# A change to a kernel

A Trainium2 kernel in raw Bass. Each change is traced through the code before it is run; then its result is given, and at the end why.

## The inputs

From the reference program:

~~~python
D_MODEL = 1024
BATCH = 1
SEQ = 256
DEPTH = 2
GDN_HEADS = 4
GDN_DK = 128
GDN_DV = 128
CONV_WIDTH = 4
GDN_CHUNK = 64
ATT_HEADS = 4
ATT_DH = 128
IDX_HEADS = 4
IDX_DH = 64
TOPK_MAX = 256
Q_BLOCK = 128
GLA_HEADS = 4
GLA_DK = D_MODEL // 2 // GLA_HEADS
GLA_DV = D_MODEL // GLA_HEADS
GLA_RANK = 16
GLA_TAU = 16.0
GLA_CHUNK = 64
N_GROUPS = 4
EXPERTS_PER_GROUP = 8
N_EXPERTS = N_GROUPS * EXPERTS_PER_GROUP
TOP_K_EXPERTS = 2
D_EXPERT = 512
MOE_BLOCK = 128
ROPE_THETA = 10000.0
EPS = 1e-6
GDN_QK = GDN_HEADS * GDN_DK
GDN_V = GDN_HEADS * GDN_DV
ATT_W = ATT_HEADS * ATT_DH
EVEN_SPLITS = [GDN_QK, GDN_QK, GDN_V, GDN_V, GDN_HEADS, GDN_HEADS,
               ATT_W, ATT_W, ATT_W, IDX_HEADS * IDX_DH, IDX_DH, IDX_HEADS]
EVEN_IN = int(sum(EVEN_SPLITS))
EVEN_MIX = GDN_V + ATT_W
ODD_SPLITS = [GLA_HEADS * GLA_DK, GLA_HEADS * GLA_DK, GLA_HEADS * GLA_DV,
              GLA_HEADS * GLA_DV, GLA_RANK]
ODD_IN = int(sum(ODD_SPLITS))
ODD_MIX = GLA_HEADS * GLA_DV
def setup_inputs(seed=0):
    out = dict(first_inputs(seed))
    for name, value in second_inputs(seed + 1).items():
        if name != "x":
            out[name + "_2"] = value
    return out
def setup_inputs(seed=0):
    import zlib
    import numpy as np
    out = dict(_drawn_inputs(seed))
    spreads = {}
    factors = {'norm_mix': 3.481,
     'norm_ffn': 2.97,
     'gdn_dt_bias': 8.0,
     'gdn_out_norm': 7.42,
     'gla_b_gate2': 4.635,
     'gla_out_norm': 8.0,
     'router_group_b': 8.0,
     'router_exp_b': 6.865,
     'hawk_norm_2': 6.181,
     'hawk_gate_a_b_2': 8.0,
     'hawk_gate_x_b_2': 8.0,
     'hawk_mem_norm_2': 8.0,
     'nsa_norm_2': 8.0,
     'nsa_pe_k_2': 8.0,
     'nsa_pe_v_2': 12.903,
     'nsa_mem_norm_2': 8.0,
     'final_norm_2': 7.961}
    for name, (base, spread) in spreads.items():
        noise = np.random.default_rng([zlib.crc32(name.encode()), seed]).standard_normal(out[name].shape)
        drawn = base * np.exp(spread * noise) if base else spread * noise
        out[name] = jnp.asarray(drawn.astype(out[name].dtype))
    for name, factor in factors.items():
        out[name] = (out[name] * factor).astype(out[name].dtype)
    return out
~~~

## The kernel

This version passes the check below. Parts that the changes do not touch are left out, as marked.

~~~python
from contextlib import ExitStack
import numpy as np
import concourse.bass as bass
from concourse import mybir
F32 = mybir.dt.float32
I32 = mybir.dt.int32
U32 = mybir.dt.uint32
ALU = mybir.AluOpType
ACT = mybir.ActivationFunctionType
AX = mybir.AxisListType
P = 128
T = 256
TT = T // P
D = 1024
KD = D // P
# ... lines 16 to 25 left out
EXPERTS = 32
GROUPS = 4
PER_GROUP = EXPERTS // GROUPS
# ... lines 29 to 35 stand in the diff
SLOPES_NSA = np.exp2(-8.0 * np.arange(1, 17) / 16).astype(np.float32)
DIL = ((128, 1), (512, 4), (2048, 16))
NSA_H = 16
HD = 64
CMP_BLOCK = 32
# ... lines 41 to 44 left out
C_IDENT = 0
# ... lines 46 to 51 left out
C_IOTA = C_CAUSAL + TT * T
C_INV = C_IOTA + EXPERTS
C_GRP = C_INV + 64 + 32
C_HEAD = C_GRP + EXPERTS
C_ANY = C_HEAD + 8
# ... lines 57 to 63 stand in the diff
def constants():
    a = np.zeros((P, C_END), np.float32)
    r, c = np.arange(P)[:, None], np.arange(P)[None, :]
# ... lines 67 to 73 left out
    d = np.zeros((P, CD_END), np.float32)
    for t in range(TT):
# ... lines 76 to 80 left out
        for n, ok in enumerate(kinds):
            d[:, (n * TT + t) * T:(n * TT + t + 1) * T] = np.where(ok, dist, FAR)
        end = np.arange(NCMP)[None, :] * CMP_STRIDE + CMP_BLOCK - 1
        cd = (i - end).astype(np.float32)
        a[:, C_ANY + t] = (cd >= 0).any(axis=1)
        far = np.where(cd >= 0, cd, FAR).astype(np.float32)
        for h in range(NSA_H):
            at = CD_CMP + ((h % 2) * TT + t) * 128 + (h // 2) * 16
            d[:, at:at + NCMP] = SLOPES_NSA[h] * far
            d[:, at + NCMP] = SLOPES_NSA[h] * np.float32(FAR)
            if t == TT - 1:
                d[:, CD_NSA + h * T:CD_NSA + (h + 1) * T] = SLOPES_NSA[h] * np.where(dist >= 0, dist, FAR).astype(np.float32)
# ... lines 93 to 101 stand in the diff
        a[:, at:at + dim // 2] = 1.0 / (np.float32(ROPE_THETA) ** (np.arange(0, dim, 2, dtype=np.float32) / np.float32(dim)))
    return a, d
class Signal:
    def __init__(self, sem):
        self.sem, self.n, self.start = sem, 0, 0
# ... lines 107 to 109 left out
    def at(self, k):
        return self.start + k
# ... lines 112 to 138 left out
def program(nc, A, consts, dists, out, last_stage=None):
    with ExitStack() as ctx, ExitStack() as end:
        names = {}
        def sb(stack, name, shape, dt=F32):
            names[name] = names.get(name, 0) + 1
            return stack.enter_context(nc.sbuf_tensor(name if names[name] == 1 else f"{name}_{names[name]}", shape, dt))
        def sem(name):
            return ctx.enter_context(nc.semaphore(name))
# ... lines 147 to 150 left out
        kc = sb(ctx, "kc", [P, C_END])
# ... lines 152 to 157 left out
        bank = [ctx.enter_context(nc.psum_tensor(f"bank{i}", [P, 512], F32)) for i in range(8)]
        expert_out = nc.dram_tensor("expert_out", (EXPERTS * CAP, D), F32, kind="Internal").ap()
        gate_rows = nc.dram_tensor("gate_rows", (2, EXPERTS, T), F32, kind="Internal").ap()
        ident = kc[:, C_IDENT:C_IDENT + P]
        ones = kc[:, C_ONES:C_ONES + P]
        triu = kc[:, C_TRIU:C_TRIU + P]
        def level(n):
            return kc[:, C_LEVEL + n * P:C_LEVEL + (n + 1) * P]
        far_pairs = kc[:, C_FAR:C_FAR + P]
        causal = kc[:, C_CAUSAL:C_CAUSAL + TT * T].rearrange("p (t s) -> p t s", t=TT)
        iota = kc[:, C_IOTA:C_IOTA + EXPERTS]
# ... lines 169 to 174 stand in the diff
            at, rows = where[name]
            return table[:, at + k0:at + (rows if n is None else k0 + n)]
# ... lines 177 to 248 left out
        for half in range(2):
# ... lines 250 to 263 left out
        for half in range(2):
# ... lines 265 to 309 left out
        gates = [memory_kv, sb(st_first, "gates1", [P, 2, D])]
# ... lines 311 to 335 left out
                xn = sb(st, "xn", [P, TT, D])
# ... lines 337 to 487 left out
        def norm_stage(src, gain, shift, dst, load=None, xn=None):
# ... lines 489 to 491 left out
                    xn = sb(st, "xn", [P, TT, D])
# ... lines 493 to 622 left out
        def to_tokens(dst, at=0, n=512, scale=1.0, src_at=0):
            return lambda pair: [(dst[:, t, at:at + n], pair[t][:, src_at:src_at + n], scale) for t in range(TT)]
        def to_channels(dst, m0, scale=1.0):
# ... lines 626 to 648 left out
                        xn = sb(st, "xn", [P, TT, D])
# ... lines 650 to 1126 left out
        def delta_rule(mixed, conv, za, gates, rn):
            U = TT * H
            with ExitStack() as st:
# ... lines 1130 to 1278 left out
                with ExitStack() as st_o:
# ... lines 1280 to 1296 left out
                    with Stage(whole, met) as block:
# ... lines 1298 to 1326 left out
                        def _(dve):
# ... lines 1328 to 1359 left out
                            for u in range(U):
                                cols = slice((u % H) * P, (u % H + 1) * P)
# ... lines 1362 to 1374 left out
        def routing_stage(layer, st, gate_free, routes, parts, gate_halves, mem, plainT):
            gains, slots, row, most, spot, late_w, rows = routes
# ... lines 1377 to 1380 left out
            index = sb(st, "index", [P, TT, 2, 8], U32)
# ... lines 1382 to 1389 left out
            spotf = sb(st, "spot_number", [P, EXPERTS])
            empty = sb(st, "spot_empty", [P, EXPERTS])
# ... lines 1392 to 1397 left out
            with Stage(whole, met) as block:
# ... lines 1399 to 1421 left out
                def _(pe):
# ... lines 1423 to 1438 left out
                    def sum_gate(j):
# ... lines 1440 to 1443 left out
                        nc.tensor.matmul(dst, ident, gate_halves[j], start=False, stop=True).then_inc(picked.up(), 1)
# ... lines 1445 to 1465 left out
                def _(dve):
# ... lines 1467 to 1509 left out
                    nc.vector.scalar_tensor_tensor(gains[:, :, :], indexf[:, :, 1, 0:2], float(EXPERTS - 2), stat[:, :, 5:7], ALU.is_lt, ALU.mult)\
# ... lines 1511 to 1519 left out
                    nc.vector.tensor_reduce(mostf[:, :], bank[5][:, TT * EXPERTS:(TT + 1) * EXPERTS], AX.X, ALU.max)
                    nc.vector.scalar_tensor_tensor(place[:, :, :], iota.unsqueeze(1).to_broadcast([P, TT, EXPERTS]), float(CAP), placed,
# ... lines 1522 to 1529 stand in the diff
                    dve.wait_ge(vector_steps.sem, vector_steps.n)
                    nc.vector.tensor_tensor(spot[:, :], spotf[:, :], empty[:, :], ALU.add)
# ... lines 1532 to 1540 left out
                    nc.vector.tensor_copy(rows[:, :], bank[6][0:EXPERTS, 0:T]).then_inc(rows_ready.up(), 1)
# ... lines 1542 to 1544 left out
        def experts_stage(layer, gates, xn, gain, shift, parts, gate_halves, taken, mem, final_row, final_row_in, next_gain, next_shift):
            c0 = first[f"experts{layer}"]
            PAIRS = EXPERTS // 2
            def layer_signal(name):
                return signal(f"{name}{layer}")
            with ExitStack() as st:
# ... lines 1551 to 1556 left out
                rows = sb(st, "weight_rows", [EXPERTS, T])
                hid_free = layer_signal("hidden_free")
                after_pair = memory_at[layer]
                bounds = sorted(after_pair)
                plainT, lastT = (taken[:, t, :, :].rearrange("p n d -> p (n d)").rearrange("p (k t) -> p k t", t=T) for t in range(TT))
                scaledT = {"hawk": mem[:, :, :].rearrange("p t d -> p (t d)").rearrange("p (k t) -> p k t", t=T), "nsa": lastT} if mem is not None else {}
# ... lines 1563 to 1569 stand in the diff
                gate_in = [layer_signal(f"gate{q}_in_") for q in range(2)]
                silu_done, gated_done = layer_signal("silu_done"), layer_signal("gated_done")
# ... lines 1572 to 1584 stand in the diff
                total_sums, roots, unused = sums[:, 0:2, :], sums[:, 2:4, :], sums[:, 4, 0:1]
                turned_rows = [taken[:, t, 1, :] for t in range(TT)]
                unscaled_rows = [taken[:, t, 0, :] if layer else x[:, t, :] for t in range(TT)]
                x_added, row_scaled, squared = signal("x_added"), signal("keys_scaled"), signal("heads_squared")
# ... lines 1589 to 1603 stand in the diff
                def chunk_of(e, part):
                    return c0 + 3 * e + part + sum(e >= 2 * pair for pair in bounds)
                def spans(first_pair, last_pair):
                    edges = [first_pair, *bounds, last_pair]
                    return list(zip(edges[:-1], edges[1:]))
                def weights(pair, q):
                    return [slot(chunk_of(2 * pair + q, part)) for part in range(3)]
                def weights_in(pe, pair, i, q, part):
                    c = chunk_of(2 * pair + q, part)
                    pe.wait_ge(landed[c % RING].sem, landed_at[c] - 16 * pair + 16 * i)
                for e in range(EXPERTS):
                    for part in range(3):
                        signalled, n = frees_from[part]
                        freed[chunk_of(e, part)] = (signalled.sem, n(e))
# ... lines 1618 to 1621 left out
                values_ready, memory_kept, memory_scaled = signal("memory_values_ready"), signal("memory_kept"), signal("memory_scaled")
                def memory_products(pe, pair, value_bank, key_bank):
# ... lines 1624 to 1628 left out
                    if n:
                        pe.wait_ge(memory_kept.sem, memory_kept.at(2 * n))
# ... lines 1631 to 1644 left out
                def keep_memory(act, pair, value_bank, key_bank):
                    n, name = bounds.index(pair), after_pair[pair]
                    act.wait_ge(values_ready.sem, values_ready.at(n + 1))
                    nc.scalar.copy(memory_v[name].rearrange("p t d -> p (t d)"), value_bank[:, :]).then_inc(memory_kept.sem, 1)
                    act.wait_ge(chunk_used.sem, used0 + n + 1)
                    nc.scalar.copy(memory_kT[name].rearrange("p m t -> p (m t)"), key_bank[:, :]).then_inc(memory_kept.sem, 1)
                def turned_bank(k):
                    return bank[k // 2][:, (k % 2) * T:(k % 2 + 1) * T]
                def norm_vector(dve):
# ... lines 1654 to 1662 left out
                    nc.vector.tensor_scalar(sums[:, 0, :], sums[:, 0, :], EPS * D, None, ALU.add).then_inc(squares.up(), 1)
# ... lines 1664 to 1681 left out
                def norm_scalar(act):
# ... lines 1683 to 1690 left out
                    nc.scalar.activation(roots[:, 0:1 + layer, :], total_sums[:, 0:1 + layer, :], ACT.Sqrt, scale=1.0 / D).then_inc(root.up(), 1)
# ... lines 1692 to 1699 left out
                with Stage(whole, met) as block:
# ... lines 1701 to 1704 left out
                    def _(pool):
                        pool.wait_ge(met.sem, start)
                        fullest = pool.value_load(most[0:1, 0:1], min_val=0, max_val=T)
                        with pool.If(fullest > CAP):
                            for q in range(2):
                                pool.dma_start(gate_b[:, q, :], gate_rows[layer, q].partition_broadcast(P)).then_inc(gate_in[q].up(16), 16)
                            flat_rows = gate_rows[layer].rearrange("e t -> (e t)")
                            with pool.Fori(0, PAIRS - 1) as i:
                                for q in range(2):
                                    e = 2 * i + q
                                    pool.wait_ge(hid_free.sem, hid_free.start + 2 + FT * (e + 1))
                                    pool.dma_start(gate_b[:, q, :], flat_rows[bass.ds((e + 2) * T, T)].partition_broadcast(P))\
# ... lines 1717 to 1727 stand in the diff
                                for n in range(2):
                                    pool.indirect_dma_start(taken[:, t, n, :], None, expert_out,
                                                            bass.IndirectOffsetOnAxis(ap=row[:, t, n:n + 1], axis=0)).then_inc(taken_in[t].sem, 16)
                    @block.tensor
# ... lines 1732 to 1803 stand in the diff
                            two_experts(0, 0, True)
# ... lines 1805 to 1811 stand in the diff
                            add_late(1)
                        with pe.Else():
                            pe.wait_ge(zeroed.sem, 1)
# ... lines 1815 to 1817 left out
                            def all_tokens(pair, i):
                                for q in range(2):
                                    e = 2 * i + q
                                    w1, w3, w2 = weights(pair, q)
                                    for part in range(2):
                                        weights_in(pe, pair, i, q, part)
                                    for f in range(FT):
                                        pe.wait_ge(hid_free.sem, hid_free.start + FT * e + f + 1)
# ... lines 1826 to 1829 left out
                                        last.then_inc(hid_ready.sem, 1)
                                    weights_in(pe, pair, i, q, 2)
                                    for f in range(FT):
                                        pe.wait_ge(hid_free.sem, hid_free.start + 2 + FT * e + f + 1)
                                        for t in range(TT):
                                            for half in range(2):
                                                last = nc.tensor.matmul(y[t][half][:, :], hid[:, f, t * P:(t + 1) * P],
                                                                        w2[:, f, half * 512:(half + 1) * 512], start=False, stop=False,
                                                                        skip_group_check=True)
                                    last.then_inc(y_done.sem, 1)
                            for a, b in spans(0, PAIRS):
                                if a in after_pair:
                                    memory_products(pe, a, bank[0], bank[1])
                                    pe.wait_ge(memory_kept.sem, memory_kept.at(2 * bounds.index(a) + 2))
# ... lines 1844 to 1848 left out
                            last.then_inc(summed.sem, 1)
                            pe.wait_ge(sum_steps.sem, 2 * TT)
# ... lines 1851 to 1855 left out
                    def _(act):
# ... lines 1857 to 1859 left out
                        with act.If(fullest > CAP):
                            act.wait_ge(signals["gate_rows_stored"].sem, signals["gate_rows_stored"].n)
                            def all_tokens(i):
                                for q in range(2):
                                    for f in range(FT):
                                        u = FT * (2 * i + q) + f
                                        act.wait_ge(hid_ready.sem, hid_ready.start + u + 1)
                                        act.wait_ge(hid_free.sem, hid_free.start + u + 1)
                                        nc.scalar.activation(act_h[:, f % 2, :], bank[f % 2][:, 0:T], ACT.Silu).then_inc(silu_done.sem, 1)
# ... lines 1869 to 1873 left out
                                with act.Fori(a, b) as i:
                                    all_tokens(i)
# ... lines 1876 to 1895 stand in the diff
                            for a, b in spans(1, PAIRS - 1):
                                if a in after_pair:
# ... lines 1898 to 1908 stand in the diff
                    def _(dve):
                        fullest = dve.value_load(most[0:1, 0:1], min_val=0, max_val=T)
                        with dve.If(fullest > CAP):
                            nc.vector.memset(zero[:, :], 0.0).then_inc(zeroed.sem, 1)
                            with dve.Fori(0, PAIRS) as i:
                                for q in range(2):
                                    dve.wait_ge(gate_in[q].sem, 16 * (i + 1))
                                    for f in range(FT):
                                        u = FT * (2 * i + q) + f
                                        dve.wait_ge(hid_ready.sem, hid_ready.start + u + 1)
                                        nc.vector.tensor_tensor(gated[:, f % 2, :], bank[2 + f % 2][:, 0:T], gate_b[:, q, :], ALU.mult)\
                                            .then_inc(gated_done.sem, 1)
                                        dve.wait_ge(gated_done.sem, u + 1)
                                        dve.wait_ge(silu_done.sem, u + 1)
                                        nc.vector.tensor_tensor(hid[:, f, :], gated[:, f % 2, :], act_h[:, f % 2, :], ALU.mult).then_inc(hid_free.sem, 1)
                            dve.wait_ge(summed.sem, 1)
                            for t in range(TT):
                                for half in range(2):
                                    cols = slice(half * 512, (half + 1) * 512)
                                    nc.vector.tensor_tensor(taken[:, t, 0, cols], y[t][half][:, :], gates[:, 1, cols], ALU.mult).then_inc(sum_steps.up(), 1)
                            dve.wait_ge(sum_steps.sem, sum_steps.n)
                            nc.vector.tensor_tensor(x[:, :, :], x[:, :, :], taken[:, :, 0, :], ALU.add).then_inc(x_added.sem, TT)
                        with dve.Else():
                            def find_members(e, q):
                                shape = [P, TT, CAP]
# ... lines 1934 to 1944 stand in the diff
                            def add_rows(t):
                                dve.wait_ge(taken_in[t].sem, 16 * 2)
                                for n in range(2):
                                    nc.vector.scalar_tensor_tensor(x[:, t, :], taken[:, t, n, :], gains[:, t, n:n + 1], x[:, t, :],
                                                                   ALU.mult, ALU.add).then_inc(merge_steps.up(), 1)
                                    dve.wait_ge(merge_steps.sem, merge_steps.n)
                            def two_experts(i, peeled, closing=False):
                                for q in range(2):
                                    e = 2 * i + q
                                    if closing and q == 0:
                                        dve.wait_ge(member_ready.sem, EXPERTS)
                                        for late_q in range(2):
# ... lines 1957 to 1977 stand in the diff
                            find_members(1, 1)
                            own_tokens(0, 0)
                            dve.wait_ge(gate_ready.sem, 1)
                            two_experts(0, True)
                            with dve.Fori(1, PAIRS - 1) as i:
# ... lines 1983 to 1992 stand in the diff
        def gla_mixer(mixed):
            DV = D // H
# ... lines 1995 to 1998 left out
            sums = gates[0][:, :, :].rearrange("p a (b n) -> p a b n", b=2)
            with ExitStack() as st:
                qT = sb(st, "gla_qT", [P, H, T])
                kT = sb(st, "gla_kT", [P, H, T])
                v = sb(st, "gla_v", [P, TT, D])
# ... lines 2004 to 2020 left out
                gate_ready, row_in, squared = signal("silu_gate_ready"), signal("gain_row_in"), signal("heads_squared")
# ... lines 2022 to 2025 left out
                def live(a, n, second):
                    s = 1 << n
                    cols = slice(s, 2 * s) if second else slice(0, s)
                    return a[:, :, :].rearrange("p h (m s) -> p (h m) s", s=2 * s)[:, :, cols]
                with Stage(whole, met) as block:
# ... lines 2031 to 2034 left out
                    def _(pe):
                        def channels(j, m0, m1):
# ... lines 2037 to 2039 left out
                            for m in range(m0, m1):
                                rows = min(P, n - m * P)
# ... lines 2042 to 2053 left out
                        def scores(n):
                            pe.wait_ge(scaled.sem, scaled.at(n + 1))
                            qn, kn = qs[n % 2], ks[n % 2]
                            if n < SMALL:
# ... lines 2058 to 2060 left out
                                for u in range(2 * H):
                                    cols = slice((u // H) * P, (u // H + 1) * P)
                                    last = nc.tensor.matmul(bank[b0 + u // H][:, (u % H) * P:(u % H + 1) * P], kn[:, u % H, cols], qn[:, u % H, cols],
                                                            start=True, stop=True)
                            elif n < LEVELS:
# ... lines 2066 to 2068 left out
                                for u in range(2 * H):
                                    for j0 in range(0, P, 2 * s):
                                        rows = max(s, 32)
# ... lines 2072 to 2097 left out
                        for u in range(2 * H):
                            cols = slice((u // H) * P, (u // H + 1) * P)
# ... lines 2100 to 2320 left out
                                    nc.vector.tensor_tensor(stat[:, w % 3, 0:m, 2], stat[:, w % 3, 0:m, 2], units[w]["gates"],
                                                            ALU.mult).then_inc(vector_steps.up(), 1)
# ... lines 2323 to 2479 left out
        def hawk_layer():
            G = len(DIL)
# ... lines 2482 to 2529 left out
        def nsa_layer():
            G = 2
# ... lines 2532 to 2731 left out
                                step(nc.vector.tensor_tensor(w, w, units[u]["gates"], ALU.mult))
# ... lines 2733 to 2803 left out
        def compress(rows, w2k, w2v, cmp_kT, cmp_v):
# ... lines 2805 to 2807 left out
            G, STEPS = 2, CMP_BLOCK // 2
# ... lines 2809 to 2910 left out
~~~

## The check

Each version is built for the chip and then run in the instruction-level simulator with its race detector on. The run must end, and the outputs must be finite and agree with the reference within bounds. A version can fail by a data race, a semaphore race, a deadlock, NaN or inf, wrong values, a read of memory that it has not written, or a refusal by the build. The simulator fills memory that was never written with NaN and refuses most reads of bytes that still belong to an earlier tile. The race detector takes semaphore waits and drains, with what follows from them, as order. Queue order serves between TensorE's matmuls and transposes, except in the row-tile case below; on another engine it does not order a compute instruction's write after an earlier compute instruction's read, whatever the distance. It also counts as data races, when nothing orders them, two engines on one PSUM bank and 32-partition quadrant, reads included; two matmuls from different row tiles of one tiling mode into one bank and quadrant; and two Pool instructions in which different Q7 cores both read or both write the same 16 partitions, the cores being counted from each operand's start partition. A wait on an engine's compute instruction covers its earlier compute instructions. Most reads of SBUF or PSUM bytes last written under another tensor's name are refused, padding included.

## Change 1, to the kernel above

~~~diff
--- before.py
+++ after.py
@@ -29,7 +29,8 @@
 FE = 512
 FT = FE // P
 LEVELS = 7
-CAP = 64
+CAP = 32
+NQ = P // CAP
 GLA_TAU = 16.0
 ROPE_THETA = 10000.0
 SLOPES_DIL = np.exp2(-8.0 * np.arange(1, 13) / 12).astype(np.float32)
@@ -57,7 +58,8 @@
 C_SLOT = C_ANY + TT
 C_FAR = C_SLOT + CAP
 C_SPOT = C_FAR + P
-C_END = C_SPOT + 2
+C_FOLD = C_SPOT + 2
+C_END = C_FOLD + CAP
 CD_NSA = 3 * TT * T
 CD_CMP = CD_NSA + 16 * T
 CD_END = CD_CMP + TT * 16 * 16
@@ -93,9 +95,10 @@
     a[:, C_HEAD:C_HEAD + 8] = np.arange(P)[:, None] // 16 == (np.arange(8)[None, :] % 2) * 4 + np.arange(8)[None, :] // 2
     a[:, C_FAR:C_FAR + P] = r // 16 < c // 16
     a[::32, C_PICK] = 1.0
-    a[:, C_SPOT] = 2 * (np.arange(P) % CAP) + np.arange(P) // CAP
+    a[:, C_SPOT] = NQ * (np.arange(P) % CAP) + np.arange(P) // CAP
     a[:, C_SPOT + 1] = np.arange(P) % CAP
     a[:, C_SLOT:C_SLOT + CAP] = 1 + np.arange(CAP)
+    a[:, C_FOLD:C_FOLD + CAP] = r % CAP == np.arange(CAP)[None, :]
     a[:, C_IOTA:C_IOTA + EXPERTS] = np.arange(EXPERTS)
     a[:, C_GRP:C_GRP + EXPERTS] = np.arange(EXPERTS) // PER_GROUP
     for at, dim in ((C_INV, 128), (C_INV + 64, IDX_DH)):
@@ -169,6 +172,7 @@
         group_of = kc[:, C_GRP:C_GRP + EXPERTS]
         pick = kc[:, C_PICK:C_PICK + 1]
         slot_number = kc[:, C_SLOT:C_SLOT + CAP]
+        fold = kc[:, C_FOLD:C_FOLD + CAP]
         head_of = kc[:, C_HEAD:C_HEAD + 8]
         def col(name, k0=0, n=None):
             table, where = (colA, COL_A) if name in COL_A else (colB, COL_B)
@@ -1522,8 +1526,8 @@
                                                    ALU.mult, ALU.add).then_inc(vector_steps.up(), 1)
                     dve.wait_ge(vector_steps.sem, vector_steps.n)
                     nc.vector.tensor_copy(most[:, :], mostf[:, :])
-                    nc.vector.tensor_scalar(spotf[:, :], iota, float(2 * CAP), kc[:, C_SPOT:C_SPOT + 1], ALU.mult, ALU.add)
-                    nc.vector.tensor_scalar(empty[:, :], bank[5][:, TT * EXPERTS:(TT + 1) * EXPERTS], kc[:, C_SPOT + 1:C_SPOT + 2], float(4 * EXPERTS * CAP),
+                    nc.vector.tensor_scalar(spotf[:, :], iota, float(NQ * CAP), kc[:, C_SPOT:C_SPOT + 1], ALU.mult, ALU.add)
+                    nc.vector.tensor_scalar(empty[:, :], bank[5][:, TT * EXPERTS:(TT + 1) * EXPERTS], kc[:, C_SPOT + 1:C_SPOT + 2], float(2 * NQ * EXPERTS * CAP),
                                             ALU.is_le, ALU.mult)
                     nc.vector.tensor_tensor(choice[:, :, 0:2, :], choice[:, :, 0:2, :], place[:, :, :].unsqueeze(2).to_broadcast([P, TT, 2, EXPERTS]),
                                             ALU.mult).then_inc(vector_steps.up(), 1)
@@ -1563,7 +1567,7 @@
                 with ExitStack() as st_r:
                     routing_stage(layer, st_r, hid_free, (gains, slots, row, most, spot, late_w, rows), parts, gate_halves, mem, plainT)
                 hid_ready, y_done = layer_signal("hidden_ready"), layer_signal("expert_out_ready")
-                room = sb(st, "hidden_room", [P, 3840])
+                room = sb(st, "hidden_room", [P, 3072])
                 gate_b, act_h, gated = (room[:, 512 * n:512 * (n + 1)].rearrange("p (q t) -> p q t", q=2) for n in range(3))
                 hid = room[:, 1536:2560].rearrange("p (f t) -> p f t", f=FT)
                 zero = room[:, 2560:3072]
@@ -1572,13 +1576,15 @@
                 zeroed, summed, sum_steps = layer_signal("zero_ready"), layer_signal("experts_summed"), layer_signal("sum_steps")
                 y = [[bank[4 + 2 * t + half] for half in range(2)] for t in range(TT)]
                 member = sb(st, "member", [P, 2, TT, CAP])
-                own_rows = room[:, 0:512]
-                own = room[:, 512:1536].rearrange("p (q c h s) -> p q c h s", q=2, c=KD // 2, h=2)
-                own_silu = room[:, 1536:2048].rearrange("p (q f) -> p q f", q=2)
-                own_hid = room[:, 2048:2304]
-                own_hidT = room[:, 2304:2816].rearrange("p (q f s) -> p q f s", q=2, f=FT)
-                own_y = room[:, 2816:3840].rearrange("p (q n) -> p q n", q=2)
-                gate_h = sb(st, "gate_halves", [P, 512])
+                QC = D // NQ
+                own_rows = room[:, 0:QC]
+                own = room[:, 256:768].rearrange("p (q c h s) -> p q c h s", q=2, c=KD // NQ, h=NQ)
+                own_up = room[:, 768:1280]
+                own_side = room[:, 1280:1792]
+                own_silu = room[:, 1792:1920]
+                own_hidT = room[:, 1920:2176].rearrange("p (q f s) -> p q f s", q=2, f=FT)
+                own_y = room[:, 2176:2688].rearrange("p (q n) -> p q n", q=2)
+                gate_h = sb(st, "gate_quarters", [P, QC])
                 late = sb(st, "late_member", [P, 2, TT, CAP])
                 lateT = sb(st, "late_memberT", [P, 2, T])
                 sums = sb(st, "stat", [P, 5, TT])
@@ -1589,15 +1595,16 @@
                 squares, root, inverse = signal("mean_square_ready"), signal("root_ready"), signal("norm_inverse_ready")
                 normed, tiles_turned = signal("normed"), signal("tiles_turned")
                 late_ready, late_turned, lateT_ready = layer_signal("late_member_ready"), layer_signal("late_member_turned"), layer_signal("late_memberT_ready")
-                gate_ready, late_sum = layer_signal("gate_halves_ready"), layer_signal("late_experts_summed")
-                total = [[bank[0], bank[1]], [bank[7], bank[2]]]
+                gate_ready, late_sum = zeroed, summed
+                total = bank[0:NQ]
                 member_ready, sorted_out, rows_copied = layer_signal("member_ready"), layer_signal("tokens_sorted"), layer_signal("own_rows_copied")
                 rows_turned, own_scaled, own_ready = layer_signal("own_rows_turned"), layer_signal("own_tokens_scaled"), layer_signal("own_tokens_ready")
-                own_silu_done, own_hid_done = silu_done, gated_done
-                hid_turned, hidT_ready = layer_signal("own_hidden_turned"), layer_signal("own_hiddenT_ready")
-                y_copied, merge_steps = layer_signal("own_out_copied"), layer_signal("merge_steps")
+                own_silu_done, hidT_ready = silu_done, gated_done
+                up_ready, up_copied, side_copied = layer_signal("own_up_ready"), layer_signal("own_up_copied"), layer_signal("own_side_copied")
+                up_turned, side_turned = layer_signal("own_up_turned"), layer_signal("own_side_turned")
+                y_copied, merge_steps = layer_signal("own_out_copied"), sum_steps
                 taken_in = [layer_signal(f"rows{t}_taken_") for t in range(TT)]
-                y_stored = [layer_signal(f"own_out{q}_stored_") for q in range(2)]
+                y_stored = gate_in
                 start = met.n
                 frees_from = [(hid_ready, lambda e: hid_ready.start + FT * (e + 1)), (hid_ready, lambda e: hid_ready.start + FT * (e + 1)),
                               (y_done, lambda e: y_done.start + e + 1)]
@@ -1717,11 +1724,11 @@
                                         .then_inc(gate_in[q].sem, 16)
                         with pool.Else():
                             pool.wait_ge(signals["expert_rows_cleared"].sem, signals["expert_rows_cleared"].n)
-                            spots = expert_out.rearrange("r (h n) -> (r h) n", h=2)
+                            spots = expert_out.rearrange("r (h n) -> (r h) n", h=NQ)
                             for e in range(EXPERTS - 2):
                                 pool.wait_ge(y_copied.sem, e + 1)
                                 pool.indirect_dma_start(spots, bass.IndirectOffsetOnAxis(ap=spot[:, e:e + 1], axis=0), own_y[:, e % 2, :], None,
-                                                        bounds_check=2 * EXPERTS * CAP - 1, oob_is_err=False).then_inc(y_stored[e % 2].sem, 16)
+                                                        bounds_check=NQ * EXPERTS * CAP - 1, oob_is_err=False).then_inc(y_stored[e % 2].sem, 16)
                             for q in range(2):
                                 pool.wait_ge(y_stored[q].sem, 16 * (PAIRS - 1))
                             for t in range(TT):
@@ -1732,72 +1739,74 @@
                     def _(pe):
                         fullest = pe.value_load(most[0:1, 0:1], min_val=0, max_val=T)
                         with pe.If(fullest <= CAP):
-                            halves = [slice(0, CAP), slice(CAP, 2 * CAP)]
+                            quarters = [slice(h * CAP, (h + 1) * CAP) for h in range(NQ)]
                             def sort_tokens(e, q):
                                 pe.wait_ge(member_ready.sem, e + 1)
                                 for t in range(TT):
-                                    for half in range(2):
-                                        last = nc.tensor.matmul(bank[0][halves[half], :], member[:, q, t, :],
-                                                                xn[:, t, half * 512:(half + 1) * 512], start=(t == 0), stop=(t == TT - 1))
+                                    for h in range(NQ):
+                                        last = nc.tensor.matmul(bank[0][quarters[h], 0:QC], member[:, q, t, :],
+                                                                xn[:, t, h * QC:(h + 1) * QC], start=(t == 0), stop=(t == TT - 1))
                                 last.then_inc(sorted_out.sem, 1)
                             def turn_tokens(e):
                                 pe.wait_ge(rows_copied.sem, e + 1)
-                                for c in range(KD // 2):
+                                for c in range(KD // NQ):
                                     last = nc.tensor.transpose(bank[1][:, c * P:(c + 1) * P], own_rows[:, c * P:(c + 1) * P], ident)
                                 last.then_inc(rows_turned.sem, 1)
+                            def products(dst, q, w):
+                                for k in range(KD):
+                                    last = nc.tensor.matmul(dst[quarters[k % NQ], :], own[:, q, k % 2, k // 2, :], w[:, k, :], start=(k < NQ), stop=(k >= KD - NQ))
+                                return last
+                            def turn_hidden(dst, rows):
+                                for f in range(FT):
+                                    last = nc.tensor.matmul(dst[:, f * CAP:(f + 1) * CAP], rows[:, f::FT], fold, start=True, stop=True)
+                                return last
                             def add_late(q):
                                 pe.wait_ge(lateT_ready.sem, 1)
                                 pe.wait_ge(y_copied.sem, EXPERTS - 1 + q)
                                 for t in range(TT):
-                                    for half in range(2):
-                                        last = nc.tensor.matmul(total[t][half][:, :], lateT[halves[half], q, t * P:(t + 1) * P], own_y[halves[half], q, :],
-                                                                start=(q == 0), stop=(q == 1))
-                                        if q == 1:
-                                            last.then_inc(late_sum.sem, 1)
+                                    for h in range(NQ):
+                                        last = nc.tensor.matmul(total[h][:, t * QC:(t + 1) * QC], lateT[quarters[h], q, t * P:(t + 1) * P],
+                                                                own_y[quarters[h], q, :], start=(q == 0 and t == 0), stop=(q == 1 and t == TT - 1),
+                                                                skip_group_check=True)
+                                if q == 1:
+                                    last.then_inc(late_sum.sem, 1)
                             def two_experts(pair, i, peeled, closing=False):
                                 for q in range(2):
                                     e = 2 * i + q
                                     w1, w3, w2 = weights(pair, q)
                                     pe.wait_ge(own_ready.sem, e + 1)
-                                    for part, w in enumerate((w1, w3)):
-                                        weights_in(pe, pair, i, q, part)
-                                        for k in range(KD):
-                                            for half in range(2):
-                                                cols = slice(half * FE // 2, (half + 1) * FE // 2)
-                                                last = nc.tensor.matmul(bank[2 + q][halves[half], part * FE // 2:(part + 1) * FE // 2],
-                                                                        own[:, q, k % 4, k // 4, :], w[:, k, cols],
-                                                                        start=(k == 0), stop=(k == KD - 1))
-                                    last.then_inc(hid_ready.sem, FT)
+                                    weights_in(pe, pair, i, q, 0)
+                                    products(bank[2], q, w1).then_inc(up_ready.sem, 1)
                                     if not closing or q == 0:
                                         sort_tokens(e + 1, 1 - q)
+                                    weights_in(pe, pair, i, q, 1)
+                                    products(bank[3], q, w3).then_inc(hid_ready.sem, FT)
+                                    pe.wait_ge(up_copied.sem, e + 1)
+                                    turn_hidden(bank[4], own_up).then_inc(up_turned.sem, 1)
+                                    if not closing or q == 0:
+                                        turn_tokens(e + 1)
+                                    pe.wait_ge(side_copied.sem, e + 1)
+                                    if closing and q == 1:
+                                        pe.wait_ge(lateT_ready.sem, 1)
+                                    turn_hidden(bank[7], own_side).then_inc(side_turned.sem, 1)
+                                    if closing and q == 1:
+                                        add_late(0)
+                                    weights_in(pe, pair, i, q, 2)
+                                    pe.wait_ge(hidT_ready.sem, e + 1)
                                     if closing and q == 0:
                                         pe.wait_ge(late_ready.sem, 1)
-                                        if bounds:
-                                            pe.wait_ge(memory_kept.sem, memory_kept.at(2 * len(bounds)))
                                         for late_q in range(2):
                                             for t in range(TT):
-                                                for half in range(2):
+                                                for h in range(NQ):
                                                     cols = slice(late_q * T + t * P, late_q * T + (t + 1) * P)
-                                                    last = nc.tensor.matmul(bank[7][halves[half], cols], late[:, late_q, t, :], ident, start=True, stop=True)
+                                                    last = nc.tensor.matmul(bank[7][quarters[h], cols], late[:, late_q, t, :], ident, start=True, stop=True)
                                         last.then_inc(late_turned.sem, 1)
-                                    pe.wait_ge(own_hid_done.sem, e + 1)
-                                    if closing and q == 1:
-                                        add_late(0)
-                                    for f in range(FT):
-                                        for half in range(2):
-                                            last = nc.tensor.matmul(bank[4][halves[half], f * CAP:(f + 1) * CAP], own_hid[:, f::FT],
-                                                                    ident[:, halves[half]], start=True, stop=True)
-                                    last.then_inc(hid_turned.sem, 1)
-                                    if not closing or q == 0:
-                                        turn_tokens(e + 1)
-                                    weights_in(pe, pair, i, q, 2)
-                                    pe.wait_ge(hidT_ready.sem, e + 1)
                                     if not peeled:
                                         pe.wait_ge(y_copied.sem, e - 1)
                                     for f in range(FT):
-                                        for half in range(2):
-                                            last = nc.tensor.matmul(bank[5 + q][halves[half], :], own_hidT[:, q, f, :],
-                                                                    w2[:, f, half * 512:(half + 1) * 512], start=(f == 0), stop=(f == FT - 1))
+                                        for h in range(NQ):
+                                            last = nc.tensor.matmul(bank[5 + q][quarters[h], 0:QC], own_hidT[:, q, f, :],
+                                                                    w2[:, f, h * QC:(h + 1) * QC], start=(f == 0), stop=(f == FT - 1))
                                     last.then_inc(y_done.sem, 1)
                             sort_tokens(0, 0)
                             turn_tokens(0)
@@ -1805,7 +1814,7 @@
                             for a, b in spans(1, PAIRS - 1):
                                 if a in after_pair:
                                     memory_products(pe, a, bank[0], bank[7])
-                                    pe.wait_ge(memory_kept.sem, memory_kept.at(2 * bounds.index(a) + 1))
+                                    pe.wait_ge(memory_kept.sem, memory_kept.at(2 * bounds.index(a) + 2))
                                 with pe.Fori(a, b) as i:
                                     two_experts(a, i, False)
                             two_experts(PAIRS - 1, PAIRS - 1, False, True)
@@ -1876,20 +1885,24 @@
                         with act.Else():
                             def copy_rows(e):
                                 act.wait_ge(sorted_out.sem, e + 1)
-                                nc.scalar.copy(own_rows[:, :], bank[0][:, :]).then_inc(rows_copied.sem, 1)
-                            def hidden(e, q):
-                                act.wait_ge(hid_ready.sem, FT * (e + 1))
-                                nc.scalar.activation(own_silu[:, q, :], bank[2 + q][:, 0:FE // 2], ACT.Silu).then_inc(own_silu_done.sem, 1)
+                                nc.scalar.copy(own_rows[:, :], bank[0][:, 0:QC]).then_inc(rows_copied.sem, 1)
+                            def copy_up(e):
+                                act.wait_ge(up_ready.sem, e + 1)
+                                nc.scalar.copy(own_up[:, :], bank[2][:, :]).then_inc(up_copied.sem, 1)
+                            def silu_up(e):
+                                act.wait_ge(up_turned.sem, e + 1)
+                                nc.scalar.activation(own_silu[:, :], bank[4][:, 0:P], ACT.Silu).then_inc(own_silu_done.sem, 1)
                             copy_rows(0)
-                            for half in range(2):
-                                rows = slice(half * CAP, (half + 1) * CAP)
-                                ins = nc.scalar.copy(gate_h[rows, :], gates[rows, 1, half * 512:(half + 1) * 512])
+                            for h in range(NQ):
+                                rows = slice(h * CAP, (h + 1) * CAP)
+                                ins = nc.scalar.copy(gate_h[rows, :], gates[rows, 1, h * QC:(h + 1) * QC])
                             ins.then_inc(gate_ready.sem, 1)
                             def two_experts(i):
                                 for q in range(2):
                                     e = 2 * i + q
-                                    hidden(e, q)
+                                    copy_up(e)
                                     copy_rows(e + 1)
+                                    silu_up(e)
                             two_experts(0)
                             for name in after_pair.values():
                                 scale_memory(act, name)
@@ -1898,11 +1911,13 @@
                                     keep_memory(act, a, bank[0], bank[7])
                                 with act.Fori(a, b) as i:
                                     two_experts(i)
-                            hidden(EXPERTS - 2, 0)
+                            copy_up(EXPERTS - 2)
                             copy_rows(EXPERTS - 1)
+                            silu_up(EXPERTS - 2)
                             act.wait_ge(late_turned.sem, 1)
                             nc.scalar.copy(lateT[:, :, :].rearrange("p q t -> p (q t)"), bank[7][:, :]).then_inc(lateT_ready.sem, 1)
-                            hidden(EXPERTS - 1, 1)
+                            copy_up(EXPERTS - 1)
+                            silu_up(EXPERTS - 1)
                         nc.scalar.activation(unused, ones[:, 0:1], ACT.Sqrt)
                         norm_scalar(act)
                     @block.vector
@@ -1934,11 +1949,11 @@
                                 nc.vector.tensor_tensor(member[:, q], slots[:, :, bass.ds(e, 1)].to_broadcast(shape),
                                                         slot_number.unsqueeze(1).to_broadcast(shape), ALU.is_equal).then_inc(member_ready.sem, 1)
                             def own_tokens(e, q):
-                                tiles = [P, KD // 2, 2, CAP]
+                                tiles = [P, KD // NQ, NQ, CAP]
                                 def tile_columns(a):
-                                    return a.rearrange("p (h c) -> p c h", h=2).unsqueeze(3).to_broadcast(tiles)
+                                    return a.rearrange("p (h c) -> p c h", h=NQ).unsqueeze(3).to_broadcast(tiles)
                                 dve.wait_ge(rows_turned.sem, e + 1)
-                                nc.vector.tensor_tensor(own[:, q], bank[1][:, :].rearrange("p (c h s) -> p c h s", c=KD // 2, h=2),
+                                nc.vector.tensor_tensor(own[:, q], bank[1][:, 0:QC].rearrange("p (c h s) -> p c h s", c=KD // NQ, h=NQ),
                                                         tile_columns(gain), ALU.mult).then_inc(own_scaled.sem, 1)
                                 dve.wait_ge(own_scaled.sem, e + 1)
                                 nc.vector.tensor_tensor(own[:, q], own[:, q], tile_columns(shift), ALU.add).then_inc(own_ready.sem, 1)
@@ -1957,21 +1972,21 @@
                                             ins = nc.vector.tensor_tensor(late[:, late_q], member[:, late_q], late_w[:, :, late_q:late_q + 1].to_broadcast([P, TT, CAP]),
                                                                           ALU.mult)
                                         ins.then_inc(late_ready.sem, 1)
+                                    dve.wait_ge(hid_ready.sem, FT * (e + 1))
+                                    nc.vector.tensor_copy(own_side[:, :], bank[3][:, :]).then_inc(side_copied.sem, 1)
                                     dve.wait_ge(own_silu_done.sem, e + 1)
-                                    nc.vector.tensor_tensor(own_hid[:, :], bank[2 + q][:, FE // 2:], own_silu[:, q, :],
-                                                            ALU.mult).then_inc(own_hid_done.sem, 1)
-                                    dve.wait_ge(hid_turned.sem, e + 1)
-                                    nc.vector.tensor_copy(own_hidT[:, q].rearrange("p f s -> p (f s)"),
-                                                          bank[4][:, 0:FE // 2]).then_inc(hidT_ready.sem, 1)
-                                    if closing and q == 1:
-                                        for t in range(TT):
-                                            add_rows(t)
-                                    else:
+                                    dve.wait_ge(side_turned.sem, e + 1)
+                                    nc.vector.tensor_tensor(own_hidT[:, q].rearrange("p f s -> p (f s)"), bank[7][:, 0:P], own_silu[:, :],
+                                                            ALU.mult).then_inc(hidT_ready.sem, 1)
+                                    if not closing or q == 0:
                                         own_tokens(e + 1, 1 - q)
                                     dve.wait_ge(y_done.sem, e + 1)
                                     if not peeled:
                                         dve.wait_ge(y_stored[q].sem, 16 * i)
-                                    nc.vector.tensor_tensor(own_y[:, q, :], bank[5 + q][:, :], gate_h[:, :], ALU.mult).then_inc(y_copied.sem, 1)
+                                    nc.vector.tensor_tensor(own_y[:, q, :], bank[5 + q][:, 0:QC], gate_h[:, :], ALU.mult).then_inc(y_copied.sem, 1)
+                                    if closing and q == 1:
+                                        for t in range(TT):
+                                            add_rows(t)
                                     if not closing:
                                         find_members(e + 2, q)
                             find_members(0, 0)
@@ -1983,10 +1998,10 @@
                                 two_experts(i, False)
                             two_experts(PAIRS - 1, False, True)
                             for t in range(TT):
-                                for half in range(2):
-                                    xs = x[:, t, half * 512:(half + 1) * 512]
-                                    dve.wait_ge(late_sum.sem, 2 * t + half + 1)
-                                    ins = nc.vector.tensor_tensor(xs, xs, total[t][half][:, :], ALU.add)
+                                for h in range(NQ):
+                                    xs = x[:, t, h * QC:(h + 1) * QC]
+                                    dve.wait_ge(late_sum.sem, 1)
+                                    ins = nc.vector.tensor_tensor(xs, xs, total[h][:, t * QC:(t + 1) * QC], ALU.add)
                                 ins.then_inc(x_added.sem, 1)
                         x_added.n += TT
                         norm_vector(dve)
~~~

### Trace

1. The diff, in order.
- Constants: `CAP` 64 to 32, new `NQ = 4`, `C_FOLD` (32 columns), `C_SPOT` column rebuilt with NQ, `fold` view.
- Routing: `spotf`, `empty` factors.
- Room: 3840 to 3072 columns, new `own_*` views, `gate_h` [P, 256].
- Signals: `gate_ready, late_sum = zeroed, summed`; `total = bank[0:NQ]`; `hidT_ready = gated_done`; `merge_steps = sum_steps`; `y_stored = gate_in`; new up/side signals.
- Pool: spots view by quarters.
- PE: quarter column tiles in banks 0, 2, 3, 5, 6 and, for `late`, 7; `turn_hidden` into banks 4 and 7; `add_late` into banks 0 to 3; memory wait 2n+2.
- ACT: `copy_up`, `silu_up`. DVE: `own_side`, product with bank 7, `add_rows` moved, final sum over four quarters.

2. Room views. own_rows is 0:256. own is 256:768 = 2·2·4·32 = 512. own_up is 768:1280, own_side 1280:1792, own_silu 1792:1920 (128). own_hidT is 1920:2176 = 2·4·32. own_y is 2176:2688 = 2·256. All lie within 3072 and are disjoint. The other branch ends at `zero = room[:, 2560:3072]`. The room shrinks by 768 columns, so space falls there.

3. Are the first products right? `own[:, q, k % 2, k // 2, :]` indexes (c, h). The rows to be turned have partition h·32+s and column tile c, hence channel tile 2h+c, with k%2 = c and k//2 = h. The gain view "p (h c)" agrees. `products` puts k in quarter k%4, with start for k<4 and stop for k>=4: two matmuls per quarter. A start clears bits per bank and 32-partition quadrant (the Trainium skill, PSUM page), so the four groups do not disturb each other. The quarters hold partial sums, and `fold` (`r % CAP == c`) with K=128 adds them while turning: `rows[:, f::FT]` by fold gives [128, 32] at f·32. SiLU and the product come after that sum. The mathematics closes.

4. Spots: `NQ*(p%32) + p//32` plus 128 times the expert gives row (32e+s)·4+h, matching "r (h n)" with n=256. The bound is 4·32·32−1 = 4095. An empty slot adds 2·4·32·32 = 8192, beyond the bound. This closes.

5. Are banks 2, 3, 4 and 7 reused too early?
- Bank 2: expert e+1 writes after PE passed `up_copied >= e+1`.
- Bank 3: PE passed `side_copied >= e+1` first.
- Bank 4: `silu_up(e)` reads it. PE writes again after `up_copied >= e+2`, an ACT instruction issued later than `silu_up(e)`, and that wait covers it.
- Bank 7: DVE's read ends with `hidT_ready` e+1, awaited by PE in the same turn.
- `own_silu`: ACT rewrites after `up_turned` e+2, issued after PE's wait on `hidT_ready` e+1.
- `own_up` and `own_side`: their next writers wait for `up_ready` and `hid_ready`, which PE raises after the turning matmuls.
No conflict is found.

6. The closing pair: for e=30 PE waits `hidT_ready >= 31`, then `late_ready`, and turns `late` into bank 7. ACT copies lateT, then does `copy_up(31)`. For e=31 PE waits `up_copied >= 32`, `side_copied >= 32` and `lateT_ready` before writing bank 7. `add_late(0)` needs `y_copied >= 31`, which DVE raises at the end of e=30. No cycle appears.
`add_late` sends row tile h only into bank h, so different row tiles never share a bank. Its start is at q=0, t=0 over all four quadrants. The t=1 columns then have clear bits and are overwritten, and q=1 accumulates. Banks 0 to 3 are drained by then through `rows_copied`, `own_ready`, `up_copied` and `side_copied`. This closes.

7. Memory products use banks 0 and 7. PE waits both copies, `2 * bounds.index(a) + 2`, before the loop writes bank 7. This closes.

8. The aliased signals now serve both branches of `dve.If(fullest > CAP)`. At run time only one branch executes, but Python traces both. The question is which ones use the counter `.n`.
- `zeroed`, `summed`: incremented through `.sem` and waited with literal 1. Harmless.
- `gate_in` as `y_stored`: Pool's dense branch calls `.up(16)`, but the sparse waits are `16 * i` and `16 * (PAIRS - 1)`, literal. Harmless.
- `gated_done` as `hidT_ready`: literal e+1. Harmless.
- `sum_steps` as `merge_steps`: both sides use `.up()` and `.n`. It needs a count.

9. Count for `sum_steps`. It is a fresh layer signal; `Signal.__init__` sets `n` to 0, and PE's dense wait `pe.wait_ge(sum_steps.sem, 2 * TT)` fits a start of zero. The body of `up` is left out, but its pairing with `.n` throughout (`vector_steps.up()` then `wait_ge(vector_steps.sem, vector_steps.n)`) shows it advances n at trace time. The dense branch is traced first: `for t ... for half ... .then_inc(sum_steps.up(), 1)` runs 4 times, n = 4, and `dve.wait_ge(sum_steps.sem, sum_steps.n)` waits 4.
The sparse branch is traced next. In `add_rows(0)`, n=0, `.then_inc(merge_steps.up(), 1)` makes n = 5, followed by `dve.wait_ge(merge_steps.sem, merge_steps.n)`, a wait for 5. In the sparse run the dense increments never execute, so the semaphore holds 1 after this instruction.

10. Could anything else bring it to 5? The remaining increments are later in the same DVE stream: n=1 of t=0, then t=1, four in all, so even their total is 4. The printed Pool, PE and ACT sparse lines do not touch it. The DVE lines between the dense increments and `add_rows` are printed and reset nothing. Before the change `merge_steps` had its own signal, so its waits were 1, 2, 3, 4. With the alias they are 5, 6, 7, 8. DVE stops at the first of them, after `y_copied` 32. PE can finish `add_late(1)`, but `x_added` and `norm_vector` never come.

11. Does the sparse branch run? It needs `fullest <= 32`. There are 256 tokens with 2 choices over 32 experts, a mean of 16. The router biases are scaled and the base draws are not given, so the maximum is not derivable. If every layer overflowed 32, the dense branch would run with consistent counts (wait 4, 4 increments) and nothing would hang. One layer at or below 32 suffices for the stop.

12. Weighing: layout, bank reuse, fold arithmetic and late sums all close. The single fault is `merge_steps = sum_steps`, whose trace-time counter carries 4 from a branch not executed. It stops the Vector queue on every schedule whenever the sparse branch is taken. The only escape is data sending all layers to the dense branch. The forecast is a hang in `add_rows`.

Verdict before the run: it deadlocks (chance of passing: 12 in 100).

### Result

The version deadlocked.

~~~text
DeadlockException: Deadlock detected!
simulate(): machine quiescent with 48 timeline(s) still parked — deadlock:
  core 0 I-3108: parked on SemWait { wait: SyncWait { sync_type: semaphore, id: 126, ant_name: Some("normed"), wait_mode: sem_ge_imm, wait_value: Some(8), wait_reg: None }, receive_overhead_ns: 29 }
  core 0 I-3254: parked on S
~~~

## Trying a fix

Steps 9 and 10 found it: `merge_steps = sum_steps` makes `add_rows` wait for 5 with only 1 counted. `I-3108`, parked on `normed` at 8, is likely a later waiter starved by it; the message is cut at I-3254. The merge count needs its own signal.

~~~diff
--- before.py
+++ after.py
@@ -1603,5 +1603,5 @@
                 up_ready, up_copied, side_copied = layer_signal("own_up_ready"), layer_signal("own_up_copied"), layer_signal("own_side_copied")
                 up_turned, side_turned = layer_signal("own_up_turned"), layer_signal("own_side_turned")
-                y_copied, merge_steps = layer_signal("own_out_copied"), sum_steps
+                y_copied, merge_steps = layer_signal("own_out_copied"), layer_signal("merge_steps")
                 taken_in = [layer_signal(f"rows{t}_taken_") for t in range(TT)]
                 y_stored = gate_in
~~~

With its own signal `merge_steps` starts at zero, so `add_rows` waits for 1 to 4 as its increments arrive, and the dense branch keeps its 4. The other aliases use literal waits. The semaphore total is a small risk: the change dropped seven signals per layer and added five, so one more still fits below the old count. The closing pair has never run to its end, and a race in the late sums may show. Chance of passing: 85 in 100.

The patched version passed the check.

The pass confirms that the count built into `merge_steps` was the fault and, in the simulator, that the closing pair and late sums complete. The patched version was not run on a chip. The patch cures the fault and gives up only one shared semaphore per layer. The other aliases stay, and the printed lines show no further place to mend. Both the trace and the try rest on the left-out body of `up`.

## Why change 1 failed

The rule comes from the code: a wait value taken from a Python counter is fixed while the program is built, and both arms of `dve.If(fullest > CAP)` are built, although one runs. Before the change `merge_steps` was a signal of its own, so its counter held only increments of the arm that waits on it. By the code a chip would hang too, since the immediate cannot be reached; not run there.

The trace in hindsight. The forecast was right. Steps 9 and 10 decided it, and their recounts agree with the code. Step 9 inferred the left-out body of `up`; the result and the one-line repair support that reading. Step 11 left open whether any layer takes the arm without overflow, and the deadlock likely settles that at least one does. The pass of the patched version, which differs only in this line, settles for the simulator, on the arms that ran, the doubts on bank reuse in step 5, the late sums in step 6 and the other shared signals in step 8.

To carry over. When two signals are merged because their uses lie in opposite arms of a runtime branch, check whether any wait takes its value from a build-time counter: increments built before that wait in the arm not taken still raise that value, while literal wait values are unaffected.
